# A change to a kernel

A Trainium2 kernel in Tile. Each change is traced through the code before it is run; then its result is given, and at the end why.

## The inputs

From the reference program:

~~~python
D_MODEL = 1024
BATCH = 1
SEQ = 512
DEPTH = 2
GRID_W = 64
CTX_LEN = 256
CONV_WIDTH = 512
CONV_TAPS = 3
HG_WIDTH = 512
HG_HEADS = 4
HG_HEAD_DIM = HG_WIDTH // HG_HEADS
MIX_WIDTH = CONV_WIDTH + HG_WIDTH
PROJ_WIDTH = 3 * CONV_WIDTH + 5 * HG_WIDTH
PROJ_SPLITS = (CONV_WIDTH, 2 * CONV_WIDTH, 3 * CONV_WIDTH, 3 * CONV_WIDTH + HG_WIDTH, 3 * CONV_WIDTH + 2 * HG_WIDTH, 3 * CONV_WIDTH + 3 * HG_WIDTH, 3 * CONV_WIDTH + 4 * HG_WIDTH)
CTX_STATE_LO = 3 * CONV_WIDTH + HG_WIDTH
CTX_STATE_HI = 3 * CONV_WIDTH + 4 * HG_WIDTH
CHUNK = 16
N_GROUPS = 4
EXPERTS_PER_GROUP = 8
N_EXPERTS = N_GROUPS * EXPERTS_PER_GROUP
TOP_K = 2
D_EXPERT = 512
ROUTE_BLOCK = 128
N_MOD = 6
NORM_EPS = 1e-6
kernel_name = 'hybrid_conv_hgrn2_hmoe_dit'
_first_inputs = setup_inputs
_narrow_inputs = setup_inputs
~~~

The reference program's inputs, by name, type and shape:

~~~text
x: float32 [1, 512, 1024]
c: float32 [1, 1024]
ctx: float32 [1, 256, 1024]
c_ctx: float32 [1024]
norm_w: float32 [2, 2, 1024]
w_ada: float32 [2, 1024, 6144]
b_ada: float32 [2, 6144]
w_in: float32 [2, 1024, 4096]
conv_w: float32 [2, 3, 512]
conv_norm_w: float32 [2, 512]
hg_lb: float32 [2, 2, 512]
hg_norm_w: float32 [2, 128]
w_out: float32 [2, 1024, 1024]
w_rg: float32 [2, 1024, 4]
b_rg: float32 [2, 4]
w_re: float32 [2, 1024, 32]
b_re: float32 [2, 32]
w_e_gu: float32 [2, 32, 1024, 1024]
w_e_down: float32 [2, 32, 512, 1024]
final_norm_w: float32 [1024]
~~~

## The kernel

This version passes the check below. Parts that the changes do not touch are left out, as marked.

~~~python
import math
from contextlib import ExitStack
import concourse.bass as bass
import concourse.tile as tile
from concourse import mybir
from concourse.bass import ds
from concourse._compat import with_exitstack
F32 = mybir.dt.float32
F32R = mybir.dt.float32r
I32 = mybir.dt.int32
BF = mybir.dt.bfloat16
AF = mybir.ActivationFunctionType
# ... lines 13 to 16 left out
D = 1024
# ... lines 18 to 26 left out
class Backbone:
    def __init__(self, tc, io, out, dbg=None):
        self.tc, self.nc, self.io, self.out, self.dbg = tc, tc.nc, io, out, dbg or {}
    def setup(self, consts, tmp, ps, dram, stp):
        nc, io = self.nc, self.io
        self.modr = [dram.tile([2, 6 * D], F32, name=f"modr{l}") for l in range(2)]
        self.rows = rows = tmp.tile([128, 128], F32, name="rows")
        nc.gpsimd.memset(rows, 0.0)
        q = nc.sync
        def put(r, src):
            q.dma_start(rows[r:r + src.shape[0], :], src)
# ... lines 38 to 53 left out
        nc.tensor.transpose(pt[:, :128], rows, self.ident)
# ... lines 55 to 91 left out
    def setup_router(self, consts, tmp):
# ... lines 93 to 153 left out
        for l in range(2):
# ... lines 155 to 174 left out
            self.rankb.append(b)
# ... lines 176 to 180 left out
            st["ps"] = ps.tile([128, 512], F32, name="ada", bufs=1)
# ... lines 182 to 194 left out
            nc.tensor.matmul(st["ps"][32 * j:32 * j + 32, :], self.sT[:, k, :], w[:, 512 * j:512 * j + 512],
                             start=k == 0, stop=k == 7)
# ... lines 197 to 199 left out
        nc.vector.tensor_add(row, st["ps"], row)
# ... lines 201 to 217 left out
    def rstd(self, pool, ss, n, width, bufs=2):
# ... lines 219 to 232 left out
    def modulated(self, l, i, H, src, pool):
        nc = self.nc
        s = 0 if i < 4 else 1
        sl = slice(128 * i, 128 * i + 128)
# ... lines 237 to 246 left out
        for h in range(2):
            mh = m[:, 4 * h:4 * h + 4, :]
            if l:
                nc.scalar.copy(H[h][:, :, 0, sl], mh)
# ... lines 251 to 274 left out
    def split_w(self, src, pool, nat=False, eng=None):
# ... lines 276 to 280 left out
        nc.scalar.copy(W[:, 0], w)
# ... lines 282 to 285 left out
    def proj_T(self, W, H, ps, ctx=True):
        nc = self.nc
        for t in ((slice(0, 384), slice(384, 768)) if ctx else (slice(0, 512),)):
# ... lines 289 to 295 left out
    def proj_N(self, W, H, i, ps, group=range(4)):
        nc = self.nc
        pa = ps.tile([128, 512], F32, name="acc", bufs=3)
        t = slice(128 * i, 128 * i + 128)
# ... lines 300 to 320 left out
    def head(self, l, hd, K2, Q2, Dk, q, Vn, SG, pool, hg, ps):
# ... lines 322 to 346 left out
        def merged(b):
            KM = pool.tile([128, TQ], F32, name="tmp", bufs=3)
            nc.scalar.copy(vw(KM[:], 0, [[2 * b, TQ // (2 * b)], [b, 2], [1, b]]), half(Kv, TOK, 0, TQ, b))
# ... lines 350 to 384 left out
        nc.scalar.copy(vw(Av, 0, [[640, 4], [1, 128]]), PA[:, 0, :].rearrange(n3, a=4))
        if not last:
            nc.scalar.copy(vw(Acv, 0, [[384, 2], [1, 128]]), PA[:, 1, :256].rearrange(n3, a=2))
        for r in range(4):
            rr = slice(32 * r, 32 * r + 32)
# ... lines 390 to 400 left out
        nc.scalar.copy(vw(Av, 128, [[1280, 2], [384, 2], [1, 128]]),
                       PA[:, 0, :].rearrange("p (a c b) -> p a c b", a=2, c=2))
        if not last:
            nc.scalar.copy(vw(Acv, 128, [[128, 2], [1, 128]]), PA[:, 1, :256].rearrange(n3, a=2))
# ... lines 405 to 410 left out
        for e in range(2):
            nc.scalar.copy(vw(Av, 1024 * e + 256 * (1 - e), [[512, 2], [1, 256]]), PA[:, e, :].rearrange(n3, a=2))
        hs = slice(128 * hd, 128 * hd + 128)
# ... lines 414 to 419 left out
        nc.scalar.copy(KT, PT)
# ... lines 421 to 426 left out
        nc.scalar.copy(S0, PT[:, :256])
# ... lines 428 to 448 left out
    def conv(self, l, cb, H, YC, CS, wcol, pool, wp, ps):
        nc = self.nc
        last = l == 1
        T = SEQ if last else TOK
        t = YC[:, cb, :T]
        W = self.split_w(wcol(4 + cb), wp)
        for p, r in self.proj_T(W, H, ps, not last):
            nc.scalar.copy(t[:, r], p)
# ... lines 457 to 498 left out
    def mixer(self, l, ps, st, ms):
# ... lines 500 to 502 left out
        T = 128 * nt
# ... lines 504 to 507 left out
        with pool("hy", "right") as hy, pool("wp", "right") as wp, pool("sg", "right") as sgp:
# ... lines 509 to 515 left out
            Vn = vnp.__enter__().tile([128, 6, 512], F32, name="Vn")
# ... lines 517 to 519 left out
            def val(W, i):
                nc.scalar.copy(Vn[:, i, :], self.proj_N(W, H, i, ps))
            with pool("p0", "right") as p0:
# ... lines 523 to 532 left out
                else:
                    W = nat(6, range(2), nc.vector)
                    with tc.manual_schedule(engines={mybir.EngineType.DVE}):
# ... lines 536 to 553 left out
            hg = hgp.__enter__()
            with pool("p1", "right") as p1:
# ... lines 556 to 560 left out
                pa = pap.__enter__()
                def background(n):
                    for _ in range(n):
                        if ada:
                            self.ada_step(*ada.pop(0), ast, pa, ps, nc.scalar, 2)
# ... lines 566 to 606 left out
                pap.__exit__(None, None, None)
                chain(3)
                hgp.__exit__(None, None, None)
                vnp.__exit__(None, None, None)
                if l == 0:
                    self.stp.__exit__(None, None, None)
# ... lines 613 to 626 left out
    def spread(self, t, out, ps):
        nc = self.nc
        n = t.shape[0]
        for h in range(0, n, 4):
# ... lines 631 to 634 left out
            nc.scalar.copy(out[:, 128 * h:128 * h + 512], p)
    def modrow(self, l, s, m):
        return self.modr[l][s:s + 1, m * D:(m + 1) * D]
    def split_c(self, l, YC, Yc):
# ... lines 639 to 641 left out
        for g0 in range(0, nt, n):
            sl = slice(128 * g0, 128 * (g0 + n))
# ... lines 644 to 648 left out
    def split_h(self, l, SG, Yh, ps):
# ... lines 650 to 652 left out
        for g0 in range(0, nt, n):
            sl = slice(128 * g0, 128 * (g0 + n))
# ... lines 655 to 664 left out
    def proj_out(self, l, hy, sgp, SG, YC, CS, p2, wp, ps):
# ... lines 666 to 687 left out
        def bc(s, m, name, c=slice(0, D), bufs=1):
# ... lines 689 to 700 left out
        for g, h in ((0, 0), (0, 1), (1, 0)):
            if h == 1:
                W.append(wo(1, 0))
            elif g == 1:
                W.append(wo(1, 1))
            for s, tiles in streams:
                m2 = bc(s, 2, "m2", slice(512 * h, 512 * h + 512), 2)
                for i in tiles:
                    part(g, h, i, W[0], m2)
            W.pop(0)
        w3 = hy.tile([128, 3, 2, D], F32, name="HA")
        w1 = hy.tile([128, 2, D], F32, name="YC")
        self.pre.append(self.load_chunks(32 * l + self.static[l][1], range(4), [w3[:, 0], w3[:, 1], w3[:, 2], w1]))
        hTs = [wp.tile([128, 8, 128], F32, name="raw", bufs=self.raw_bufs) for _ in range(2)]
        rows = {}
        for s, tiles in streams:
            m2 = bc(s, 2, "m2", slice(512, 1024), 2)
# ... lines 718 to 720 left out
            for i in tiles:
                rows[i] = (m2, ab[:, 0], ab[:, 1])
        def chain(i, rs):
            x = self.X[:, i, :]
            t1 = W3[:, i % 3, :]
            nc.vector.scalar_tensor_tensor(t1, x, rs, rows[i][1], op0=OP.mult, op1=OP.mult)
            nc.vector.tensor_add(t1, t1, rows[i][2])
            nc.sync.dma_start(self.h2[128 * i:128 * i + 128, :], t1)
            hT = hTs[i % 2]
            for hh in range(2):
# ... lines 731 to 734 left out
                nc.scalar.copy(hT[:, 4 * hh:4 * hh + 4, :], pt.rearrange("p (k t) -> p k t", k=4))
# ... lines 736 to 740 left out
            nc.scalar.copy(lt, pl[:, :128])
# ... lines 742 to 746 left out
        for i in range(nt + 2):
            if i < nt:
                part(1, 1, i, W[0], rows[i][0])
# ... lines 750 to 758 left out
        self.pre.append(self.load_chunks(32 * l + self.static[l][2], (0,), [w3[:, 2]]))
    def route(self, l, pool, ps):
# ... lines 761 to 833 left out
        stat = self.static[l]
        ns = len(stat)
        sl = slice(stat[0], stat[0] + ns)
# ... lines 837 to 892 left out
        slot, blk = pf[:, 1], pf[:, 0]
# ... lines 894 to 916 left out
        of = T([1], p=32)
# ... lines 918 to 927 left out
        pg = T([nt])
        nc.vector.reduce_sum(pg, eg.rearrange("p (a b) -> p a b", b=4), axis=AX)
        nc.vector.reciprocal(pg, pg)
# ... lines 931 to 934 left out
        tt(self.G[:, 0, :nt], pg, den, OP.mult)
# ... lines 936 to 964 left out
        rows = T([3, 32])
        nc.vector.tensor_copy(rows, rk[:, 128:224].rearrange("p (v e) -> p v e", v=3))
        base, room, fl = rows[:, 0], rows[:, 1], rows[:, 2]
# ... lines 968 to 970 left out
        w = tt(AP_[:, 0], pos, bt(room), OP.is_ge)
# ... lines 972 to 978 left out
        nc.scalar.copy(self.pf[:, :, :, :nt], pf)
# ... lines 980 to 990 left out
        for n, k, f in self.pairs[l]:
            for h in range(2):
                pr = slice(64 * h, 64 * h + 64)
                s_ = slice(f + h, f + h + 2 * k - 1, 2)
# ... lines 995 to 1004 left out
        for n, k, f in self.pairs[l]:
            for h in range(2):
                pr = slice(64 * h, 64 * h + 64)
                nc.vector.tensor_copy(self.gt128[pr, :, n:n + k], self.gt64[pr, :, f + h:f + h + 2 * k - 1:2])
        yield
    def load_chunks(self, e, which, tiles, q=None):
# ... lines 1011 to 1013 left out
        i = slice(e, e + 1) if isinstance(e, int) else ds(e, 1)
# ... lines 1015 to 1020 left out
    def ring(self, n=6):
        out = []
        for _ in range(n):
            pool, name = self.slots.pop(0)
            self.slots.append((pool, name))
            out.append(pool.tile([128, 2, D], F32, name=name))
# ... lines 1027 to 1029 left out
    def scatter(self, yb, idx, rows):
        nc = self.nc
        st = nc.gpsimd.indirect_dma_start(
            out=rows, out_offset=bass.IndirectOffsetOnAxis(ap=idx, axis=0), in_=yb, in_offset=None,
            bounds_check=rows.shape[0] - 1, oob_is_err=False)
        for o in self.scats:
            self.tc.declare_no_dep(st.ins, o.ins, reason="each row is written by one block")
        self.scats.append(st)
    def gather(self, xb, idx, rows):
        self.nc.gpsimd.indirect_dma_start(
            out=xb, out_offset=None, in_=rows, in_offset=bass.IndirectOffsetOnAxis(ap=idx, axis=0),
            bounds_check=rows.shape[0] - 1, oob_is_err=False)
# ... lines 1042 to 1044 left out
    def rows_in(self, kind, idx, xb, pool, ps):
# ... lines 1046 to 1050 left out
        xT = []
        for a in range(0, w // 128, 4):
# ... lines 1053 to 1056 left out
            t = pool.tile([128, 4, 128], F32, name="xT", bufs=self.xT_bufs)
            nc.vector.tensor_copy(t[:, :n].rearrange("p a b -> p (a b)"), pt[:, :128 * n])
            xT.append(t)
        q = w // 128
        return [xT[(k % q) // 4][:, k % q % 4, kind * (k // q):kind * (k // q) + kind] for k in range(8)]
    def gate_up(self, kind, xT, c, gu, pg):
        nc = self.nc
        f = 128 // kind
        for k in (2 * c, 2 * c + 1):
            st, sp = k == 0, k == 7
            if f == 1:
                for u in range(2):
                    nc.tensor.matmul(pg[u], xT[k], gu[:, k % 2, 512 * u:512 * u + 512], start=st, stop=sp)
            else:
                w = D // f
                for u in range(f):
                    nc.tensor.matmul(pg[kind * u:kind * u + kind, :w], xT[k], gu[:, k % 2, w * u:w * u + w],
                                     start=st, stop=sp)
    def activate(self, kind, pg, pool, ps):
        nc = self.nc
        hT = pool.tile([128, 4, 128], F32, name="hT", bufs=2)
        if kind == 128:
            h = pool.tile([128, 512], F32, name="au", bufs=2)
            nc.scalar.activation(h, pg[0], AF.Sigmoid)
            nc.vector.tensor_mul(h, pg[0], h)
            nc.vector.tensor_mul(h, pg[1], h)
# ... lines 1083 to 1085 left out
            nc.scalar.copy(hT.rearrange("p a b -> p (a b)"), pt)
            return [hT[:, k, :] for k in range(4)]
        f = 128 // kind
        w = D // f
        au = pool.tile([128, 512], F32, name="au", bufs=2)
        nc.scalar.copy(au[:, :w], pg[:, :w])
        pt = ps.tile([128, 512], F32, name="pS", bufs=2)
        for j in range(w // 128):
            nc.tensor.transpose(pt[:, 128 * j:128 * j + 128], self.every_other(au, j), self.ident)
        pv = pt[:, :w].rearrange("p (j u s) -> p j u s", u=2, s=64)
        hT = vw(hT[:], 0, [[64, w // 128], [1, 64]])
        nc.scalar.activation(hT, pv[:, :, 0, :], AF.Sigmoid)
        nc.vector.tensor_mul(hT, pv[:, :, 0, :], hT)
        nc.vector.tensor_mul(hT, pv[:, :, 1, :], hT)
        if f == 2:
            return [hT[:, k, :] for k in range(4)]
        return [hT[:, k % 2, 32 * (k // 2):32 * (k // 2) + 32] for k in range(4)]
    def down(self, kind, hT, dn, idx, pool, ps, last=False):
        nc = self.nc
        f = 128 // kind
        w = D // f
        if len(idx) == 2:
            return self.down_here(kind, hT, dn, idx, pool, ps, last)
        idx, g0, g1 = idx
        def scale(pr, o, c):
            nc.scalar.activation(ms[pr, :o], self.m5s[pr, 1, c], AF.Copy, scale=g1[pr])
            nc.vector.scalar_tensor_tensor(ms[pr, :o], self.m5s[pr, 0, c], g0[pr], ms[pr, :o], op0=OP.mult, op1=OP.add)
        if f == 1:
            for h in range(2):
                c = slice(512 * h, 512 * h + 512)
                ms = pool.tile([128, 512], F32, name="au", bufs=2)
                scale(slice(0, 128), 512, c)
                py = ps.tile([128, 512], F32, name="acc", bufs=3)
                for k in range(4):
                    nc.tensor.matmul(py, hT[k], dn[k // 2][:, k % 2, c], start=k == 0, stop=k == 3)
                yb = pool.tile([128, 512], F32, name="ys", bufs=4)
                nc.vector.tensor_mul(yb, py, ms)
                self.scatter(yb, idx[h], self.yb.rearrange("t (f d) -> (t f) d", f=2))
            return
        ms = pool.tile([128, 512], F32, name="au", bufs=2)
        for u in range(f):
            scale(slice(kind * u, kind * u + kind), w, slice(w * u, w * u + w))
        yb = pool.tile([128, 512], F32, name="ys", bufs=4)
        py = ps.tile([128, 512], F32, name=self.py[0], bufs=self.py[1])
        for k in range(4):
            for u in range(f):
                nc.tensor.matmul(py[kind * u:kind * u + kind, :w], hT[k], dn[k // 2][:, k % 2, w * u:w * u + w],
                                 start=k == 0, stop=k == 3)
        nc.vector.tensor_mul(yb[:, :w], py[:, :w], ms[:, :w])
        self.scatter(yb[:, :w], idx, self.yb.rearrange("t (f d) -> (t f) d", f=f))
    def down_here(self, kind, hT, dn, idx, pool, ps, last):
        nc = self.nc
        tok, gate = idx
        f = 128 // kind
        w = D // f
        grp = self.groups.setdefault(kind, [])
        e = len(grp)
        if not grp:
            self.YB.append(self.YB.pop(0))
            self.into[kind] = self.YB[-1]
        YB = self.into[kind]
        grp.append(tok)
        if len(grp) == f:
            self.tokens(kind, pool)
        if f == 1:
            for h in range(2):
                c = slice(512 * h, 512 * h + 512)
                py = ps.tile([128, 512], F32, name="acc", bufs=3)
                for k in range(4):
                    nc.tensor.matmul(py, hT[k], dn[k // 2][:, k % 2, c], start=k == 0, stop=k == 3)
                nc.vector.scalar_tensor_tensor(YB[:, c], py, gate, self.m5[:, c], op0=OP.mult, op1=OP.mult)
        else:
            py = ps.tile([128, 512], F32, name=self.py[0], bufs=self.py[1])
            part = [(slice(kind * ((e - u) % f), kind * ((e - u) % f) + kind), slice(w * u, w * u + w)) for u in range(f)]
            for k in range(4):
                if k == 2 and last:
                    for _ in range(10):
                        nc.tensor.matmul(ps.tile([128, 512], F32, name="pS", bufs=2), self.onesb,
                                         self.onesb[:, 0:1].to_broadcast([128, 512]), start=True, stop=True)
                for pr, c in part:
                    nc.tensor.matmul(py[pr, :w], hT[k], dn[k // 2][:, k % 2, c], start=k == 0, stop=k == 3)
# ... lines 1167 to 1173 stand in the diff
        grp = self.groups[kind]
        tk = pool.tile([128, 4], F32, name="tk", bufs=2)
        if len(grp) < f:
            nc.vector.memset(tk, 4096.0)
        for g in range(f):
            pr = slice(kind * g, kind * g + kind)
            for u in range(f):
                e = (u + g) % f
                if e < len(grp):
                    nc.vector.tensor_copy(tk[pr, u:u + 1], grp[e][pr])
        for i in range(4):
            for u in range(f):
                nc.vector.tensor_scalar(self.OT[:, u, 128 * i:128 * i + 128], self.io128, 128.0 * i, tk[:, u:u + 1],
                                        op0=OP.add, op1=OP.is_equal)
    def merge(self, kind, ps):
# ... lines 1189 to 1202 stand in the diff
            else:
                t = ps.tile([128, 2, 512], F32, name="pA", bufs=1)
                pa = [t[:, 0, :], t[:, 1, :]]
            for c in range(0, D, n):
                for v in range(2):
                    nc.tensor.matmul(pa[c // 512][:, c % 512:c % 512 + n], self.OT[:, c // w, 128 * i:128 * i + 128],
                                     YR[:, v, c:c + n], start=v == 0, stop=v == 1)
            for h in range(2):
                x = self.X[:, i, 512 * h:512 * h + 512]
                nc.vector.tensor_add(x, pa[h], x)
    def begin(self, w, units, xp, ps):
        xT = self.take_rows(units, xp, ps)
        pg = self.sums(units, ps)
        self.chunks(w, units, xT, pg, range(4))
        return w, units, pg
    def take_rows(self, units, xp, ps):
        return [self.rows_in(kind, ri, self.rows_tile(kind), xp, ps) for kind, ri, wi in units]
    def sums(self, units, ps):
        pg = []
        for j, (kind, ri, wi) in enumerate(units):
            if kind < 128:
                pg.append(ps.tile([128, 512], F32, name="acc", bufs=3))
            elif j == 0:
                p = ps.tile([128, 2, 512], F32, name="pA", bufs=1)
                pg.append([p[:, 0, :], p[:, 1, :]])
            else:
                pg.append([ps.tile([128, 512], F32, name="acc", bufs=3) for _ in range(2)])
        return pg
    def chunks(self, w, units, xT, pg, cs):
        for c in cs:
            for j, u in enumerate(units):
                self.gate_up(u[0], xT[j], c, w[c], pg[j])
    def banks(self, units):
        return sum(1 if u[0] < 128 else 2 * (j > 0) for j, u in enumerate(units))
    def ahead(self, l, units, now):
        if l and (len(units) > 1 or units[0][0] == 128):
            return 0
        n = self.banks(units)
        if n + self.banks(now) <= 3 and units[0][0] + now[0][0] < 256:
            return 2
        return 1 if n < 3 else 0
    def end(self, b, pool, ps, last=False, between=None):
        w, units, pg = b
        act = lambda j: self.activate(units[j][0], pg[j], pool, ps)
        hT = [act(0)]
        for j, (kind, ri, wi) in enumerate(units):
            if j + 1 < len(units):
                hT.append(act(j + 1))
            elif between is not None:
                between()
            self.py = ("ada", 1) if between is not None and j + 1 == len(units) else ("acc", 3)
            self.down(kind, hT[j], w[4:], wi, pool, ps, last)
    def rows_tile(self, kind):
        ts = self.xbs[0 if kind == 128 else 1]
        ts.append(ts.pop(0))
        return ts[-1]
    def units(self, l, r):
        out, f, n, p = [], self.col0[l][r], self.rooms[l][r], self.pair0[l][r]
        while n:
            kind = 128 if n >= 128 else 64 if n >= 64 else 32
            t, c = {128: (self.idx128, p), 64: (self.idx64, f), 32: (self.idx32, f)}[kind]
            g = getattr(self, f"gt{kind}")[:, :, c:c + 1]
            wi = t[:, 1, c:c + 1] if kind < 128 else [t[:, 1 + h, c:c + 1] for h in range(2)]
            wi = (getattr(self, f"tk{kind}")[:, c:c + 1], g[:, 0]) if l else (wi, g[:, 0], g[:, 1])
            out.append((kind, t[:, 0, c:c + 1], wi))
            n, f, p = n - kind, f + kind // 64, p + kind // 128
        return out
    def moe(self, l, stat, xp, mp, ps, ms2):
        tc, nc, io = self.tc, self.nc, self.io
        if l:
            self.m5 = mp.tile([128, D], F32, name="m5")
            self.spread(self.m5r, self.m5, ps)
            for i in range(2):
                self.YB.append(self.X[:, 4 + i, :])
                nc.gpsimd.memset(self.YB[-1], 0.0)
# ... lines 1278 to 1289 stand in the diff
        ws, xT, pg, done = {}, {}, {}, {}
        def load(n):
            if n not in ws:
                r = order[n]
                e = nc.sync.value_load(self.eid[0:1, r:r + 1], min_val=32 * l, max_val=32 * l + 31)
                ws[n] = self.load_expert(e, self.ring())
        def rows(n):
            if n not in xT:
                load(n)
                xT[n] = self.take_rows(units[n], xp, ps)
        def chunks(n, k):
            rows(n)
            if n not in pg:
                pg[n] = self.sums(units[n], ps)
            self.chunks(ws[n], units[n], xT[n], pg[n], range(done.get(n, 0), k))
# ... lines 1305 to 1330 stand in the diff
        NOV = self.NOV
        scats = self.scats
        _, vals = nc.values_load_multi_w_load_instructions(self.nov[0:1, 0:1], min_val=0, max_val=NOV)
        ms2.__exit__(None, None, None)
        with tc.If(vals[0] > 0):
            cm = mp.tile([128, 33], F32, name="cm")
            nc.vector.tensor_scalar(cm[:, :32], self.prefix[:, 1:33], self.pcol[:, :1], None, op0=OP.is_le)
            nc.vector.reduce_sum(cm[:, 32:33], cm[:, :32], axis=AX)
            tp = ps.tile([128, 512], F32, name="pS", bufs=2)
            nc.tensor.transpose(tp[:1, :128], cm[:, 32:33], self.ident)
            ei = mp.tile([1, NOV], I32, name="ei")
            nc.vector.tensor_scalar(ei, tp[:1, :NOV], float(32 * l), None, op0=OP.add)
            tab = [ps.tile([128, 512], F32, name="acc", bufs=3) for _ in range(3)]
            nb = float(self.ncols[l])
            io = self.io128[:, :64].unsqueeze(1).to_broadcast([128, 2, 64])
            for c in range(2):
                for i in range(nt):
                    o = mp.tile([128, 512], F32, name="au", bufs=2)
                    nc.vector.tensor_scalar(o[:, :128].rearrange("p (f b) -> p f b", f=2), io,
                                            self.pf[:, 1, c, i:i + 1], None, op0=OP.is_equal)
                    ob, oT = o[:, 256:256 + NOV], o[:, 384:384 + NOV]
                    nc.vector.tensor_scalar(ob, self.io128[:, :NOV], nb, self.pf[:, 0, c, i:i + 1], op0=OP.add,
                                            op1=OP.is_equal)
                    nc.vector.tensor_scalar(oT, ob, self.val[:, 0, i:i + 1], None, op0=OP.mult)
                    nc.vector.scalar_tensor_tensor(oT, ob, self.val[:, 1, i:i + 1], oT, op0=OP.mult, op1=OP.add)
                    nc.tensor.matmul(tab[0][:, :NOV], o[:, :128], oT, start=c + i == 0, stop=c == 1 and i == nt - 1)
                    nc.vector.tensor_scalar(oT, ob, self.G[:, c, i:i + 1], None, op0=OP.mult)
                    nc.tensor.matmul(tab[2][:, :NOV], o[:, :128], oT, start=c + i == 0, stop=c == 1 and i == nt - 1)
                    if c and not l:
                        nc.tensor.matmul(tab[1][:, :NOV], o[:, :128], ob, start=i == 0, stop=i == nt - 1)
            ti = mp.tile([128, 512], F32, name="au", bufs=2)
            c0, c1, c2, c3 = (ti[:, NOV * v:NOV * v + NOV] for v in range(4))
            if l:
                nc.vector.tensor_scalar(c1, tab[0][:, :NOV], 1024.0, None, op0=OP.add)
                nc.vector.tensor_copy(c2, tab[2][:, :NOV])
                nc.vector.memset(c3, 0.0)
            else:
                nc.vector.tensor_scalar(c3, tab[0][:, :NOV], 512.0 - 1024.0, None, op0=OP.is_ge)
                nc.vector.tensor_mul(c3, tab[2][:, :NOV], c3)
                nc.vector.tensor_sub(c2, tab[2][:, :NOV], c3)
                nc.vector.tensor_copy(c1, tab[1][:, :NOV])
                nc.vector.scalar_tensor_tensor(c1, tab[0][:, :NOV], 2.0, c1, op0=OP.mult, op1=OP.add)
                nc.vector.tensor_scalar(c1, c1, 2.0, self.off[64][:, 1:2], op0=OP.mult, op1=OP.add)
            nc.vector.tensor_scalar(c0, tab[0][:, :NOV], 2.0, self.off[64][:, 0:1], op0=OP.mult, op1=OP.add)
            tp = ps.tile([128, 512], F32, name="pS", bufs=2)
            for c in range(4):
                nc.tensor.transpose(tp[:NOV, 128 * c:128 * c + 128], ti[:, NOV * c:NOV * c + NOV], self.ident)
            tx = (mp.tile([128, 512], F32, name="au", bufs=2) if l else mp.tile([128, 512], F32, name="ys", bufs=4))[:NOV]
            nc.vector.tensor_copy(tx, tp[:NOV, :])
            nc.sync.dma_start(self.xidx, tx)
            ring = self.ring()
            with tc.For_i(0, vals[0], 1) as j:
                e = nc.sync.value_load(ei[0:1, ds(j, 1)], min_val=32 * l, max_val=32 * l + 31)
                w = self.load_expert(e, ring)
                xf = mp.tile([128, 4], F32, name="xf", bufs=1)
                with nc.allow_non_contiguous_dma(reason="one index per partition"):
                    nc.sync.dma_start(xf, self.xidx[ds(j, 1), :].rearrange("a (c p) -> p (a c)", p=128))
                ix = mp.tile([128, 2], I32, name="ix", bufs=1)
                nc.vector.tensor_copy(ix, xf[:, :2])
                self.scats = []
                wi = (xf[:, 1:2], xf[:, 2:3]) if l else (ix[:, 1:2], xf[:, 2:3], xf[:, 3:4])
# ... lines 1392 to 1398 stand in the diff
        y = cp.tile([128, 2, D], F32, name="y", bufs=3)
        rows = self.ybs[l].rearrange("(t j) d -> t (j d)", j=2)[128 * i:128 * i + 128, :]
        n = 1 if i else 2
        for j in range(n):
            nc.sync.dma_start(y.rearrange("p a b -> p (a b)")[:, 2 * D // n * j:2 * D // n * (j + 1)],
                              rows[:, 2 * D // n * j:2 * D // n * (j + 1)])
        x = self.X[:, i, :]
        for j in range(2):
            nc.vector.tensor_add(x, x, y[:, j, :])
    def finish(self):
        tc, nc, io = self.tc, self.nc, self.io
        with tc.tile_pool(name="fin", bufs=1, side="right", reuse_waits="tile") as cp:
            fw = cp.tile([128, D], F32, name="fw")
            nc.sync.dma_start(fw, io["final_norm_w"].rearrange("(a d) -> a d", a=1).to_broadcast([128, D]))
            for i in range(4):
                x = self.X[:, i, :]
                o = cp.tile([128, D], F32, name="o", bufs=4)
                ss = cp.tile([128, 1], F32, name="ss", bufs=2)
                nc.scalar.activation(o, x, AF.Square, accum_out=ss)
                r = self.rstd(cp, ss, 1, D)
                nc.vector.scalar_tensor_tensor(o, x, r[:, :1], fw, op0=OP.mult, op1=OP.mult)
                nc.sync.dma_start(self.out[0, 128 * i:128 * i + 128, :], o)
    def pool(self, name, l, side):
        return self.tc.tile_pool(name=f"{name}{l}", bufs=1, side=side, reuse_waits="tile")
    def dbgout(self, l, **k):
        for n, t in k.items():
            if f"{n}{l}" in self.dbg:
                a = t[:]
                if a.dtype == F32R:
                    a = a.bitcast(F32)
                self.nc.sync.dma_start(self.dbg[f"{n}{l}"], a)
    rooms = [[320, 192, 128, 96, 96, 96] + [64] * 10 + [32] * 13 + [0] * 3,
             [160, 96, 96, 96] + [64] * 8 + [32] * 17 + [0] * 3]
    static = [[7, 8, 9], [7, 8, 9]]
    order = [[6, 16, 7, 17, 0, 18, 19, 1, 20, 21, 2, 22, 8, 3, 23, 9, 4, 24, 10, 5, 25, 11, 12, 26, 13, 14, 27, 15, 28],
             [4, 12, 5, 13, 0, 14, 15, 1, 16, 6, 17, 2, 18, 7, 19, 3, 20, 8, 21, 9, 22, 10, 23, 11, 24, 25, 26, 27, 28]]
    NOV = 28
    def plan(self):
        self.col0, self.pair0, self.ncols, self.split, self.pairs = [], [], [], [], []
        for rooms in self.rooms:
            f = p = 0
            col0, pair0, pairs, c64, c32 = [], [], [], [], []
            for n in rooms:
                col0.append(f)
                pair0.append(p)
                if n >= 128:
                    pairs.append((p, n // 128, f))
                c64 += range(f, f + n // 64)
                if n % 64:
                    c32.append(f + n // 64)
                f, p = f + -(-n // 64), p + n // 128
            self.col0.append(col0)
            self.pair0.append(pair0)
            self.ncols.append(f)
            self.split.append((max(c64) + 1, min(c32)))
            self.pairs.append(pairs)
    def run(self, stop=99):
        tc, nc = self.tc, self.nc
        self.plan()
        with ExitStack() as st:
            consts = st.enter_context(tc.tile_pool(name="consts", bufs=1, side="left"))
            ps = st.enter_context(tc.tile_pool(name="ps", bufs=1, space=PSUM))
            dram = st.enter_context(tc.tile_pool(name="dram", bufs=1, space=DRAM))
            self.modc = [[consts.tile([128, 8, 2], F32, name=f"mc{l}{m}") for m in range(2)] for l in range(2)]
            self.modA = [consts.tile([128, 8, 2], F32, name=f"mA{l}") for l in range(2)]
            self.stp = tc.tile_pool(name="st", bufs=1, side="left", reuse_waits="tile")
            stp = self.stp.__enter__()
            with tc.tile_pool(name="tmp", bufs=1, side="right", reuse_waits="tile") as tmp:
                self.setup(consts, tmp, ps, dram, stp)
            self.h2 = dram.tile([TOK, D], F32, name="h2")
            self.xidx = dram.tile([self.NOV, 512], F32, name="xidx")
            self.ybs = [dram.tile([256 * 6, D], F32, name="yb"), None]
            for l in range(2):
                with ExitStack() as ms:
                    self.mixer(l, ps, st, ms)
                    if stop == 4 * l:
                        return
                    with ExitStack() as rs:
                        r = []
                        for i, n in enumerate((3, 3, 2, 3)):
                            p = rs.enter_context(self.pool(f"r{i}", l, "right"))
                            r.append([(p, f"w{j}") for j in range(n)])
                        ms2 = tc.manual_schedule(engines={mybir.EngineType.SP})
                        ms2.__enter__()
                        r0, r1, r2, r3 = r
                        ra = self.slots
                        with self.pool("mx", l, "right") as xp:
                            self.scats = []
                            self.yb = self.ybs[l]
# ... lines 1488 to 1494 stand in the diff
                                if l:
                                    setattr(self, "tk" + n, xp.tile([128, k], F32, name="tk" + n))
                            self.xbs = [[], [xp.tile([128, 512], F32, name=f"xb{i}") for i in range(3)]]
                            for t in self.xbs[1]:
                                nc.gpsimd.memset(t, 0.0)
                            with self.pool("rt", l, "right") as rp, self.pool("xq", l, "right") as xq:
                                e, chunk = 32 * l + self.static[l][2], [128, 2, D]
                                xw = xp.tile(chunk, F32, name="xw")
                                self.slots = list(r3)
                                if l:
                                    wl = self.ring(1) + [xq.tile(chunk, F32, name="xq"), self.X[:, 4:6, :], xw] + self.ring(1)
                                else:
                                    wl = self.ring(1) + [xq.tile(chunk, F32, name="xq"), xw] + self.ring(2)
                                late = 5
                                self.pre[2] += self.load_chunks(e, range(1, late), wl[:late - 1])
                                if l:
                                    self.slots = r3[2:] + ra[:4] + r1 + r2 + r0[2:] + r3[:1] + ra[4:] + r0[:2] + r3[1:2]
                                else:
                                    self.slots = ra[:4] + r1 + r2 + r0[2:] + r3[:1] + ra[4:] + r0[:2] + r3[1:]
                                rt = self.route(l, rp, ps)
                                next(rt)
                                stat = []
                                for j, w in enumerate(self.pre):
                                    c = slice(j, j + 1)
                                    g = self.gts[:, :, c]
                                    wi = (self.tks[:, c], g[:, 0]) if l else (self.idxs[:, 1, c], g[:, 0], g[:, 1])
                                    stat.append(self.begin(w, [(32, self.idxs[:, 0, c], wi)], xp, ps))
                                    if j == 1:
                                        self.pre[2] += self.load_chunks(e, range(late, 6), wl[late - 1:], nc.gpsimd)
                                if l == 0:
                                    pool, name = self.slots.pop(0)
                                    self.m5s = pool.tile([128, 2, D], F32, name=name)
                                    for s in range(2):
                                        nc.sync.dma_start(self.m5s[:, s], self.modrow(l, s, 5).to_broadcast([128, D]))
                                xw = xp.tile(chunk, F32, name="xw")
                                nc.gpsimd.memset(xw, 0.0)
                                self.xbs[0], self.YB = ([xw[:, 0]], [xw[:, 1]]) if l else ([xw[:, 0], xw[:, 1]], [])
                                next(rt)
                            self.dbgout(l, L=self.L, G=self.G, eid=self.eid, nov=self.nov)
                            if stop == 4 * l + 1:
                                return
                            with self.pool("moe", l, "right") as mp:
                                self.moe(l, stat, xp, mp, ps, ms2)
                if stop == 4 * l + 2:
                    return
            self.finish()
@with_exitstack
def kernel_body(ctx, tc, io, out):
    Backbone(tc, io, out).run()
_INS = ["x", "c", "ctx", "c_ctx", "norm_w", "w_ada", "b_ada", "w_in", "conv_w", "conv_norm_w", "hg_lb", "hg_norm_w",
        "w_out", "w_rg", "b_rg", "w_re", "b_re", "w_e_gu", "w_e_down", "final_norm_w"]
def kernel(**inputs):
    import numpy as _np
    import concourse.bacc as _bacc
    import concourse.tile as _tile
    from concourse import mybir as _mybir
    from concourse.bass_utils import run_bass_kernel_spmd as _run
    nc = _bacc.Bacc("TRN2", target_bir_lowering=False, num_devices=1, dynamic_dma_scratch_size=8192)
    arrays, io = {}, {}
    for name in _INS:
        a = _np.ascontiguousarray(inputs[name])
        arrays[f"in_{name}"] = a
        io[name] = nc.dram_tensor(f"in_{name}", a.shape, _mybir.dt.from_np(a.dtype), kind="ExternalInput").ap()
    out = nc.dram_tensor("out", (1, SEQ, D), F32, kind="ExternalOutput").ap()
    with _tile.TileContext(nc) as tc:
        kernel_body(tc, io, out)
    r = _run(nc, [arrays], core_ids=[0])
    return r.results[0]["out"]
~~~

## The check

Each version is built for the chip and then run in the instruction-level simulator with its race detector on. The run must end, and the outputs must be finite and agree with the reference within bounds. A version can fail by a data race, a semaphore race, a deadlock, NaN or inf, wrong values, a read of memory that it has not written, or a refusal by the build. The simulator fills memory that was never written with NaN and refuses most reads of bytes that still belong to an earlier tile. Tile gives a tile its slot at its first write; tiles of one tag take their slots in the order in which the code first writes them, while other ready work may be reordered; a deadlock over slots is found when the kernel is built.

## Change 1, to the kernel above

~~~diff
--- before.py
+++ after.py
@@ -1167,7 +1167,20 @@
             for pr, c in part:
                 nc.vector.scalar_tensor_tensor(YB[pr, c], py[pr, :w], gate[pr], self.m5[pr, c], op0=OP.mult, op1=OP.mult)
         if len(grp) == f:
-            self.merge(kind, ps)
+            self.complete(kind, ps)
+    def complete(self, kind, ps):
+        nc = self.nc
+        self.merges(ps)
+        YB, YR = self.into[kind], self.YR
+        del self.groups[kind]
+        for h in range(2):
+            c = slice(512 * h, 512 * h + 512)
+            nc.scalar.copy(YR[:, 0, c], YB[:, c])
+            nc.gpsimd.tensor_sub(YR[:, 1, c], YB[:, c], YR[:, 0, c].bitcast(F32))
+        self.full.append(kind)
+    def merges(self, ps):
+        while self.full:
+            self.merge(self.full.pop(0), ps)
     def tokens(self, kind, pool):
         nc = self.nc
         f = 128 // kind
@@ -1189,14 +1202,8 @@
         nc = self.nc
         f = 128 // kind
         w = D // f
-        YB = self.into[kind]
-        del self.groups[kind]
         n = min(w, 512)
         YR = self.YR
-        for h in range(2):
-            c = slice(512 * h, 512 * h + 512)
-            nc.scalar.copy(YR[:, 0, c], YB[:, c])
-            nc.gpsimd.tensor_sub(YR[:, 1, c], YB[:, c], YR[:, 0, c].bitcast(F32))
         for i in range(4):
             if i % 2:
                 pa = [ps.tile([128, 512], F32, name="acc", bufs=3) for _ in range(2)]
@@ -1278,12 +1285,13 @@
             self.OT = mp.tile([128, 4, 512], F32R, name="OT")
             self.YR = mp.tile([128, 2, D], F32R, name="YR")
             self.groups, self.into = {}, {}
+        self.full = []
         left = [u[0] for r in self.order[l] for u in self.units(l, r)]
         def flush():
             for kind in list(self.groups):
                 if kind not in left:
                     self.tokens(kind, mp)
-                    self.merge(kind, ps)
+                    self.complete(kind, ps)
         order = self.order[l]
         N = len(order)
         units = [self.units(l, r) for r in order]
@@ -1305,26 +1313,38 @@
             done[n] = k
         for b in stat[:-1]:
             self.end(b, mp, ps)
+        mpe = tc.manual_schedule(engines={mybir.EngineType.PE})
+        mpe.__enter__()
         for n in range(-1, N):
             now = units[n] if n >= 0 else stat[-1][1]
             k = self.ahead(l, units[n + 1], now) if n + 1 < N - 1 else 0
             if n >= 0:
                 rows(n)
-            if k:
+                if len(now) > 1:
+                    self.merges(ps)
+                chunks(n, 3)
+            room = k and sum(2 if u[0] == 128 else 1 for u in now + units[n + 1]) <= self.xT_bufs
+            if room:
                 rows(n + 1)
             if n >= 0:
                 chunks(n, 4)
-            cur = (ws[n], units[n], pg[n]) if n >= 0 else stat[-1]
+            if k:
+                rows(n + 1)
+            self.merges(ps)
             if k == 2:
                 chunks(n + 1, 1)
-            self.end(cur, mp, ps, n == N - 1, (lambda: chunks(n + 1, k)) if k else None)
+            self.end((ws[n], units[n], pg[n]) if n >= 0 else stat[-1], mp, ps, n == N - 1,
+                     (lambda: chunks(n + 1, k)) if k else None)
             if l and n >= 0:
                 for u in units[n]:
                     left.remove(u[0])
                 flush()
             if n + 1 == N - 1:
+                self.merges(ps)
+                mpe.__exit__(None, None, None)
                 load(n + 1)
                 self.overflow(l, xp, mp, ps, ms2)
+        self.merges(ps)
     def overflow(self, l, xp, mp, ps, ms2):
         tc, nc = self.tc, self.nc
         nt = 4 if l else 6
@@ -1392,7 +1412,8 @@
                 self.end(self.begin(w, [(64, ix[:, 0:1], wi)], xp, ps), mp, ps)
                 if l:
                     self.tokens(64, mp)
-                    self.merge(64, ps)
+                    self.complete(64, ps)
+                    self.merges(ps)
         self.scats = scats
     def combine(self, l, i, cp):
         nc = self.nc
@@ -1488,7 +1509,7 @@
                             if l:
                                 self.m5r = xp.tile([8, 128], F32, name="m5r")
                                 nc.scalar.dma_start(self.m5r, self.modrow(l, 0, 5).rearrange("a (r j) -> (a r) j", j=128))
-                            self.xT_bufs = 3 if l else 4
+                            self.xT_bufs = 3 if l else 6
                             ns, nb = len(self.static[l]), self.ncols[l]
                             for n, k in (("64", nb), ("32", nb), ("128", 8), ("s", ns)):
                                 setattr(self, "gt" + n, xp.tile([128, 2 - l, k], F32, name="gt" + n))
~~~

### Trace

1. Hunks, in order.
 - `down_here` ends in `complete`, which merges whatever is pending, copies YB to YR (ACT and GpSimd), deletes the group and appends to `self.full`.
 - `merges` drains that list.
 - `merge` keeps only the matmuls of OT and YR into pA (i even) or two acc banks (i odd), and the adds into X.
 - `moe` sets `self.full = []`; `flush` calls `complete`.
 - The loop runs under a PE manual schedule, with `chunks(n, 3)`, `room` and later merges.
 - `overflow` calls `complete` and then `merges`.
 - `xT_bufs` for layer 0 goes from 4 to 6.

2. Names. `self.full` is set before `flush`, before any `end`, and for both layers. `self.YR` and `self.into` are read only in `complete`, which only `down_here`, the l-only branch of overflow and `flush` reach. In layer 0 `down` takes the three-element index, so `merges` meets an empty list. At n = N-1, k is 0, so `room = k and ...` never indexes `units[n + 1]`.

3. Can OT be overwritten before a deferred merge reads it? `tokens` writes `self.OT` before `complete` runs `self.merges(ps)`. If a kind were pending when another group filled, the old merge would read the new tokens. The loop drains `full` before every `end`, so this needs two completions inside one `end` plus `flush`. Layer 1 must be counted.

4. Layer 1 rooms: r0 = 160 gives [128, 32]; r1 to r3 = 96 give [64, 32]; r4 to r11 are 64; r12 to r28 are 32. The three static units put three in group 32.
 - n=0 (r4): 64 count 1.
 - n=1 (r12): 32 reaches 4, full=[32].
 - n=2 (r5): merged first, then 64 reaches 2.
 - n=3 (r13): 32 count 1.
 - n=4 (r0): 128 completes at once; 32 goes to 2, no second `tokens`.
 - n=5, 6: 32 to 3, then 4, completes.
 - n=7 (r1): 64 to 1, 32 to 1.
 - n=8: 32 to 2. n=9 (r6): 64 completes. n=10: 32 to 3.
 - n=11 (r2): 64 to 1, 32 to 4, only 32 completes.
 - n=12: 32 to 1. n=13: 64 completes. n=14: 32 to 2.
 - n=15 (r3): 64 to 1, 32 to 3, none completes.
 - n=16: 32 completes. n=17: 64 completes.
 - n=19 and 21 pair two 64s; n=18, 20, 22 bring 32 to 3.
 - n=23 (r11): 64 to 1 and none left, so `flush` completes 64 with `full` empty.
 - n=24: merged first, then 32 completes. n=25 to 27: 32 to 3. n=28: 32 to 4, and the final `merges` drains it.
 No `end` plus `flush` holds two completions, so the numbers close the hazard, although the code order alone does not.

5. YR and YB. `complete` drains pending merges before rewriting YR. It copies YB at completion, before that buffer rotates to a new group. The three YB buffers are used as before.

6. Overflow. At n=27 `self.merges(ps)` empties the list before `load` and the If. Inside the For, `tokens(64)`, `complete`, `merges` run together. Group 64 was deleted at n=23, so `down_here` starts a fresh one of length 1, below f=2. Nothing stays pending across the back edge. `mpe` exits before `ms2`, innermost first.

7. With PE in program order, can xT slots block? A 128 unit is read as w=1024, two tiles; smaller kinds take one (the line setting w is left out, but the return expression and the `w // 128` loop fit). Layer 0, r0 = 320 gives [128, 128, 64]: 5 tiles, and all its transposes precede its chunks. Four slots would block there; six do not. Layer 1's largest is [128, 32], 3 tiles in 3 slots.

8. Early rows. `room` admits `rows(n + 1)` before `chunks(n, 4)` only when both sets fit: n=4 in layer 0 gives 5+1=6. In layer 1, n=4, 3+1=4 exceeds 3, so rows wait until all reads of xT[n] are issued. At n=-1 the static xT reads were issued in `begin`. Each xT copy therefore waits only on earlier PE instructions.

9. acc, pA and a merge after `chunks(n, 4)`. Merge i=0 wants pA, which pg[n] may hold. At that point `full` is nonempty only for a single unit, because `len(now) > 1` drained it earlier. A 128 unit frees pA through the Sigmoid and two DVE products, none behind a later PE instruction. A small unit holds one acc and frees it by an ACT copy; i=1 needs two of three. The `au` slot those need depends on older transposes only.

10. Drain before chunks with several units: could pg[n] already be open? `ahead` returns 0 in layer 1 for such units, so it is not. The next unit's `chunks(n + 1, 1)` is issued after the merges.

11. Layer 0 at r0: pA plus three acc are held. `end` issues act(0), act(1), whose reads free two acc, then down(0) uses acc; act(2) frees the third. hT has two slots, and the third hT waits for down(0), earlier in PE order. Then `between` opens acc for n+1, and the last py is `ada`. `ms` shares `au`, whose earlier readers are transposes and DVE products, none behind a later PE instruction.
 Case k=2 with now [64, 32]: two acc plus one for n+1. Both acc of now leave by ACT copies, so down(0)'s py can follow.
 Before r0, k is 0, since banks are 3.

12. pS has two slots. Rows' transposes leave by DVE copies to xT, covered in steps 7 and 8; activation's leave to hT. Neither needs a later transpose.

13. Weights. `rows(n + 1)` still loads in order n, n+1 on SP, and six tiles per expert come from a ring of at least eleven names plus `ra`. Two experts need 12; the printed `ra[:4]` alone raises the pool to 15, less one for m5s, so 14. Chunks n+1 do not wait on tiles of a later expert.

14. PSUM accumulation. The transposes write other tiles and banks than the open groups of pg[n], so splitting chunks 0–2 from 3, with transposes between, clears no bits of pg[n]. The start and stop flags still follow k=0 and k=7. The Trainium skill's PSUM page makes clearing a matter of one bank and its quadrants, and these banks differ.

15. Operands. The GpSimd subtraction touches only YB and YR in SBUF, and no operand is new. Space: layer 0 grows by two tiles of 2 KiB. It lacks the 20 KiB of OT, YR and m5 that layer 1 holds, but the total cannot be formed.

16. Weighing. The riskiest access is the deferred read of OT after `tokens`; the order list closes it, since no `end` fills two groups. PE order deadlocks close through the xT counts and through releases on ACT and DVE. What remains is layer 0 space and the unseen handling of the PE manual schedule. The forecast is a pass.

Verdict before the run: it passes the check (chance of passing: 75 in 100).

### Result

The version passed the check. It also gave the right result on a Trainium2 chip.

## Why change 1 passed

A near version deadlocked:

~~~text
DeadlockException: Deadlock detected!
Tile xT_5995 (needed by I-5996, InstTensorCopy from kernel.py::1058) is waiting for a slot of tag 'xT' (without tag= or offset=, a tile's tag is its name) of pool 'mx0' (bufs=4); all of that tag's slots are held by xT_5961, xT_5968, xT_5978, xT_5985.
Tile w2_6220 (needed by I-6226, InstDMACopy from kernel.py::1017) is waiting for a slot of tag 'w2' (without tag= or offset=, a tile's tag is its name) of pool 'r00' (bufs=1); all of that tag's slots are held by w2_5941.
If the tiles on a line above must be live at the same time, raise bufs= for their tag or give some of them another tag.
  line 1577, in kernel: with _tile.TileContext(nc) as tc:
~~~

From that version to this one:

~~~diff
--- before.py
+++ after.py
@@ -1324,8 +1324,11 @@
                     self.merges(ps)
                 chunks(n, 3)
-            if k:
+            room = k and sum(2 if u[0] == 128 else 1 for u in now + units[n + 1]) <= self.xT_bufs
+            if room:
                 rows(n + 1)
             if n >= 0:
                 chunks(n, 4)
+            if k:
+                rows(n + 1)
             self.merges(ps)
             if k == 2:
@@ -1507,5 +1510,5 @@
                                 self.m5r = xp.tile([8, 128], F32, name="m5r")
                                 nc.scalar.dma_start(self.m5r, self.modrow(l, 0, 5).rearrange("a (r j) -> (a r) j", j=128))
-                            self.xT_bufs = 3 if l else 4
+                            self.xT_bufs = 3 if l else 6
                             ns, nb = len(self.static[l]), self.ncols[l]
                             for n, k in (("64", nb), ("32", nb), ("128", 8), ("s", ns)):
~~~

The easiest place to break is `rows(n)` at layer 0's n=4. `self.rooms[0][0]` is 320, so `units` gives [128, 128, 64]. `take_rows` makes 2 + 2 + 1 = 5 `xT` tiles before the first `gate_up` matmul reads any. Under the added `manual_schedule` for PE, those matmuls stay behind all the transposes.

The near version had four slots. Its message, pool 'mx0' with bufs=4, shows `xT_5995` waiting while four tiles hold them. The ids pair as 5961/5968 and 5978/5985, then 5995, so this is likely exactly two 128-row units and the start of the third. The fifth tile's copy waits for a slot that is freed only after unit 0's matmuls of chunk 1, and `chunks` puts the third unit's chunk 0 matmuls, which read the fifth tile, before those on PE. That closes the circle. The `w2_6220` wait is likely a consequence, since `w2_5941` is held by an expert whose chunks never finish.

`self.xT_bufs = 3 if l else 6` supplies the fifth slot, and one for the 32-row unit fetched early. In layer 1 the `room` test is false at n=4, since 3 + 1 = 4 exceeds 3, so `rows(n + 1)` comes only after `chunks(n, 4)`. By the printed code the same circle would not arise there without it: the 128 unit's first tile is read only in chunks 0 and 1, already issued on PE by then, so the fourth tile's copy can take its slot, and the remaining matmuls of unit set n do not read the fourth tile (not run). Before the change PE was outside the manual schedule, so chunk matmuls could precede the last transpose. The rule comes from the code and the message.

The trace in hindsight. The forecast was right. Step 7 decided it: it counted five tiles for r0 and said that four slots would block, which is what the near version's message shows. Step 8's 5 + 1 = 6 and 3 + 1 = 4 both recount correctly. Step 4's layer 1 completion list, recounted, also holds, with no `end` plus `flush` filling two groups. One sentence of step 2 is false: `self.YR` is also read in `merge`, and `self.into` in `down_here`. Neither is reached with them unset, since layer 0 leaves `self.full` empty and never calls `down_here`, so the conclusion stands. The result settles the open doubt of step 15, layer 0 space, and those over the PE manual schedule. Step 7 rested partly on the left-out line that sets `w`, and step 13 on the unseen length of `ra`.

To carry over. When an engine is put under a manual schedule, count the tiles of each tag that the largest unit set writes before its first reader on that engine, plus any fetched ahead of the last reader, and compare each layer's count with `bufs`.
